# A change to a kernel

A Trainium2 kernel in Tile. Each change is traced through the code before it is run; then its result is given, and at the end why.

## The inputs

From the reference program:

~~~python
D_MODEL = 1024
BATCH = 1
SEQ = 256
DEPTH = 1
RET_HEADS = 4
RET_DK = 128
RET_DV = 256
RET_QK = RET_HEADS * RET_DK
RET_V = RET_HEADS * RET_DV
RET_CHUNK = 128
MOBA_HEADS = 8
MOBA_DH = 128
MOBA_W = MOBA_HEADS * MOBA_DH
MOBA_BLOCK = 256
MOBA_TOPK = 3
MOBA_QCHUNK = 16
IN_WIDTHS = (RET_QK, RET_QK, RET_V, RET_V, MOBA_W, MOBA_W, MOBA_W, MOBA_W, D_MODEL, D_MODEL)
D_IN = sum(IN_WIDTHS)
NORM_EPS = 1e-6
kernel_name = "hybrid_retention_moba_gated"
_drawn_inputs = setup_inputs
def setup_inputs(seed: int = 0) -> dict:
    key = jax.random.key(seed)
    ks = jax.random.split(key, 9)
    d = D_MODEL
    x = jax.random.normal(ks[0], (BATCH, SEQ, d), jnp.float32)
    ln_w = 1.0 + 0.02 * jax.random.normal(ks[1], (DEPTH, d), jnp.float32)
    w_in = jax.random.normal(ks[2], (DEPTH, d, D_IN), jnp.float32) * d ** -0.5
    ret_gn_w = 1.0 + 0.02 * jax.random.normal(ks[3], (DEPTH, RET_V), jnp.float32)
    w_ret_o = jax.random.normal(ks[4], (DEPTH, RET_V, d), jnp.float32) * RET_V ** -0.5
    w_moba_o = jax.random.normal(ks[5], (DEPTH, MOBA_W, d), jnp.float32) * MOBA_W ** -0.5
    w_out = jax.random.normal(ks[6], (DEPTH, d, d), jnp.float32) * d ** -0.5
    final_norm_w = 1.0 + 0.02 * jax.random.normal(ks[7], (d,), jnp.float32)
    return {"x": x, "ln_w": ln_w, "w_in": w_in, "ret_gn_w": ret_gn_w, "w_ret_o": w_ret_o,
            "w_moba_o": w_moba_o, "w_out": w_out, "final_norm_w": final_norm_w}
def setup_inputs(seed=0):
    import zlib
    import numpy as np
    out = dict(_drawn_inputs(seed))
    spreads = {}
    factors = {'ln_w': 3.913, 'ret_gn_w': 8.0, 'final_norm_w': 2.867}
    for name, (base, spread) in spreads.items():
        noise = np.random.default_rng([zlib.crc32(name.encode()), seed]).standard_normal(out[name].shape)
        drawn = base * np.exp(spread * noise) if base else spread * noise
        out[name] = __import__('jax').numpy.asarray(drawn.astype(out[name].dtype))
    for name, factor in factors.items():
        out[name] = (out[name] * factor).astype(out[name].dtype)
    return out
~~~

## The kernel

This version passes the check below.

~~~python
import math
from contextlib import ExitStack
import concourse.bass as bass
import concourse.tile as tile
from concourse import mybir
from concourse.masks import make_identity
from concourse._compat import with_exitstack
F32 = mybir.dt.float32
F32R = mybir.dt.float32r
AF = mybir.ActivationFunctionType
ALU = mybir.AluOpType
AX = mybir.AxisListType
P = 128
S = 256
D = 1024
KT = D // P
NT = S // P
GW = 512
EPS = 1e-6
RET_HEADS = 4
RET_DV = 256
MOBA_HEADS = 8
MASKED = -1e37
WARM = 5
MQ, MK, MV, MG = 3072, 4096, 5120, 6144
RQ, RK, RV, RG = 0, 512, 1024, 2048
GR, GM = 7168, 8192
@with_exitstack
def hybrid_kernel(ctx: ExitStack, tc, xT, x, w_in, gn_w, w_ret_o, w_moba_o, w_out, fn_w, decay, out):
    nc = tc.nc
    cst = ctx.enter_context(tc.tile_pool(name="cst", bufs=1))
    wp = ctx.enter_context(tc.tile_pool(name="wp", bufs=1))
    ac = ctx.enter_context(tc.tile_pool(name="ac", bufs=1))
    wk = ctx.enter_context(tc.tile_pool(name="wk", bufs=2))
    pm = ctx.enter_context(tc.tile_pool(name="pm", bufs=4, space=bass.MemoryType.PSUM))
    pa = ctx.enter_context(tc.tile_pool(name="pa", bufs=2, space=bass.MemoryType.PSUM))
    def win(c):
        return w_in[:, c:c + GW]
    groups = [
        (win(RV), "N"), (win(RV + GW), "N"), (win(RQ), "T"), (win(RK), "T"),
        (win(MQ), "T"), (win(MK), "T"), (win(MV), "N"),
        (win(MQ + GW), "T"), (win(MK + GW), "T"), (win(MV + GW), "N"),
        (win(RG), "N"), (win(RG + GW), "N"),
        (win(MG), "T"), (win(MG + GW), "T"),
        (win(GR), "T"), (win(GR + GW), "T"), (win(GM), "T"), (win(GM + GW), "T"),
        (w_ret_o[:, 0:GW], "T"), (w_ret_o[:, GW:], "T"),
        (w_moba_o[:, 0:GW], "T"), (w_moba_o[:, GW:], "T"),
        (w_out[:, 0:GW], "N"), (w_out[:, GW:], "N"),
    ]
    NG = len(groups)
    raw, wh, wl = {}, {}, {}
    def load(g, c):
        src = groups[g][0].rearrange("(k p) c -> p k c", p=P)
        t = wp.tile([P, 2, GW], F32, name="raw", tag="raw", bufs=6)
        raw[g, c] = t
        if g == 0:
            for j in range(2):
                k = 2 * c + j
                sx = slice(KT + k * S if k else 0, KT + (k + 1) * S)
                nc.sync.dma_start(xt[:, sx], xT[:, sx])
                for cs in cut(g, k):
                    nc.sync.dma_start(t[:, j, cs], src[:, k, cs])
        else:
            nc.sync.dma_start(t, src[:, 2 * c:2 * c + 2])
    def cut(g, k):
        return (slice(0, S), slice(S, GW)) if (g, k) == (0, 0) else (slice(0, GW),)
    def split(g, c):
        r = raw.pop((g, c))
        h = wp.tile([P, 2, GW], F32R, name="wh", tag="wh", bufs=8)
        l = wp.tile([P, 2, GW], F32R, name="wl", tag="wl", bufs=8)
        wh[g, c], wl[g, c] = h, l
        if g in (0, NG - 1):
            for j in range(2):
                if g == 0:
                    split_x(2 * c + j)
                for cs in cut(g, 2 * c + j):
                    nc.scalar.activation(h[:, j, cs], r[:, j, cs], AF.Copy)
                    nc.vector.tensor_sub(l[:, j, cs], r[:, j, cs], h[:, j, cs].bitcast(F32))
        else:
            nc.scalar.activation(h, r, AF.Copy)
            nc.vector.tensor_sub(l, r, h.bitcast(F32))
    nc.scalar.preload_act_table(AF.Sqrt)
    warm = cst.tile([P, GW], mybir.dt.bfloat16, name="warm")
    nc.vector.memset(warm, 0.0)
    pw = pa.tile([P, 512], F32, name="ps_s", tag="s")
    for i in range(WARM):
        nc.tensor.matmul(pw, warm[:, :P], warm, start=True, stop=True)
    xt = ac.tile([P, KT + KT * S], F32, name="xt", tag="big8")
    lnw = xt[:, :KT]
    gnw = cst.tile([P, KT], F32, name="gnw")
    for c in range(4):
        load(0, c)
    xn = ac.tile([P, NT, D], F32, name="xn", tag="xn")
    xr = x.rearrange("(t p) d -> p t d", p=P)
    for c in range(4):
        load(1, c)
        if c % 2:
            nc.sync.dma_start(xn[:, c // 2], xr[:, c // 2])
    dec = cst.tile([P, RET_HEADS, 3 * P], F32, name="dec")
    ident = cst.tile([P, P], F32, name="ident")
    make_identity(nc, ident)
    rel = cst.tile([P, 3 * P], F32, name="rel")
    for c0, w, base in ((0, P, 0), (P, S, P)):
        nc.gpsimd.iota(rel[:, c0:c0 + w], pattern=[[1, w]], base=-base, channel_multiplier=-1,
                       allow_small_or_imprecise_dtypes=True)
        nc.gpsimd.affine_select(rel[:, c0:c0 + w], rel[:, c0:c0 + w], pattern=[[-1, w]],
                                compare_op=ALU.is_ge, fill=MASKED, base=base, channel_multiplier=1)
    xs = ac.tile([P, KT, 2, S], F32R, name="xs", tag="xs")
    xh, xl = xs[:, :, 0], xs[:, :, 1]
    def split_x(k):
        xk = xt[:, KT + k * S:KT + (k + 1) * S]
        nc.scalar.activation(xh[:, k], xk, AF.Copy, scale=lnw[:, k:k + 1])
        nc.vector.scalar_tensor_tensor(xl[:, k], xk, lnw[:, k:k + 1], xh[:, k].bitcast(F32),
                                       op0=ALU.mult, op1=ALU.subtract)
    def rsqrt(y, a, tmp):
        nc.scalar.activation(tmp, a, AF.Sqrt)
        nc.vector.reciprocal(y, tmp)
        nc.vector.tensor_mul(tmp, y, y)
        nc.vector.tensor_mul(tmp, tmp, a)
        nc.vector.tensor_scalar(tmp, tmp, -0.5, 1.5, op0=ALU.mult, op1=ALU.add)
        nc.vector.tensor_mul(y, y, tmp)
    rs = cst.tile([P, NT], F32, name="rs")
    rsb = cst.tile([P, S], F32, name="rsb")
    rsq = cst.tile([P, S], F32, name="rsq")
    def x_stats():
        ss = cst.tile([P, NT], F32, name="ss")
        tmp = cst.tile([P, NT], F32, name="sst")
        for t in range(NT):
            nc.scalar.activation(reto[:, t], xn[:, t], AF.Square, accum_out=ss[:, t:t + 1])
        nc.vector.tensor_scalar(ss, ss, 1.0 / D, EPS, op0=ALU.mult, op1=ALU.add)
        rsqrt(rs, ss, tmp)
    def x_stats_t():
        ps = pa.tile([P, 512], F32, name="ps_s", tag="s")
        for t in range(NT):
            nc.tensor.matmul(ps[:, t * P:(t + 1) * P], rs[:, t:t + 1].to_broadcast([P, P]), ident,
                             start=True, stop=True)
        nc.vector.tensor_copy(rsb, ps[:, :S])
        nc.scalar.activation(rsq, ps[:, :S], AF.Copy, scale=1.0 / math.sqrt(P))
    def proj_n(g, ah, al, t, c0=0, n=GW):
        ps = pm.tile([P, GW], F32, name="ps_m", tag="m")[:, :n]
        sl = slice(t * P, (t + 1) * P)
        if g == 0:
            nc.tensor.matmul(ps, warm[:, :P], warm, start=True, stop=False)
        for k in range(KT):
            for cs in cut(g, k) if g == 0 else (slice(0, n),):
                h, l = (w[g, k // 2][:, k % 2, c0 + cs.start:c0 + cs.stop] for w in (wh, wl))
                nc.tensor.matmul(ps[:, cs], ah[:, k, sl], h, start=g > 0 and k == 0, stop=False)
                nc.tensor.matmul(ps[:, cs], ah[:, k, sl], l, start=False, stop=False)
                nc.tensor.matmul(ps[:, cs], al[:, k, sl], h, start=False, stop=k == KT - 1)
        return ps
    def proj_t(g, a, i):
        ps = pm.tile([P, 2, S], F32, name="ps_m", tag="m")
        cs = slice(i * P, (i + 1) * P)
        for k in range(KT):
            h, l = wh[g, k // 2][:, k % 2, cs], wl[g, k // 2][:, k % 2, cs]
            nc.tensor.matmul(ps, h, a(k), start=k == 0, stop=False)
            nc.tensor.matmul(ps[:, 0], l, a(k)[:, 0], start=False, stop=k == KT - 1)
        return ps
    qT, kT, V = {}, {}, {}
    oT = ac.tile([P, MOBA_HEADS, S], F32, name="oT", tag="oT")
    def new_qk(n):
        return ac.tile([P, 4, S], F32, name=n, tag="qk", bufs=4)
    def new_v(n, dt=F32):
        return ac.tile([P, GW], dt, name=n, tag="v", bufs=8)
    tS, PT = {}, {}
    def attn_scores(h):
        q, k, i = qT[h // 4], kT[h // 4], h % 4
        ps = pa.tile([P, 512], F32, name="ps_s", tag="s")
        nc.tensor.matmul(ps[:, 0:P], q[:, i, 0:P], k[:, i, 0:P], start=True, stop=True)
        nc.tensor.matmul(ps[:, P:3 * P], q[:, i, P:S], k[:, i, :], start=True, stop=True)
        s = wk.tile([P, 3 * P], F32, name="tS", tag="tS", bufs=3)
        st = wk.tile([P, 6], F32, name="st", tag="st", bufs=2)
        slope = 2.0 ** (-8.0 * (h + 1) / MOBA_HEADS)
        nc.vector.scalar_tensor_tensor(s, rel, slope, ps[:, :3 * P], op0=ALU.mult, op1=ALU.add)
        segs = (slice(0, P), slice(P, 3 * P))
        for j, sg in enumerate(segs):
            nc.vector.tensor_reduce(st[:, j:j + 1], s[:, sg], axis=AX.X, op=ALU.max, negate=True)
        for j, sg in enumerate(segs):
            nc.scalar.activation(s[:, sg], s[:, sg], AF.Exp, bias=st[:, j:j + 1],
                                 accum_out=st[:, 2 + j:3 + j])
        nc.vector.reciprocal(st[:, 4:6], st[:, 2:4])
        for j, sg in enumerate(segs):
            nc.vector.tensor_scalar_mul(s[:, sg], s[:, sg], st[:, 4 + j:5 + j])
        tS[h] = s
    def attn_transpose(h):
        s = tS.pop(h)
        ps = pa.tile([P, 512], F32, name="ps_t", tag="t", bufs=1)
        for j in range(3):
            nc.tensor.transpose(ps[:, j * P:(j + 1) * P], s[:, j * P:(j + 1) * P], ident)
        ph = wk.tile([P, 3 * P], F32R, name="ph", tag="ph", bufs=2)
        pl = wk.tile([P, 3 * P], F32R, name="pl", tag="pl", bufs=2)
        p1 = wk.tile([P, P], F32, name="p1", tag="p1", bufs=2)
        nc.scalar.activation(ph[:, :S], ps[:, :S], AF.Copy)
        nc.scalar.activation(p1, ps[:, S:3 * P], AF.Copy)
        nc.vector.tensor_sub(pl[:, :S], ps[:, :S], ph[:, :S].bitcast(F32))
        PT[h] = ph, pl, p1
    def attn_pv(h):
        (ph, pl, p1), (vh, vl, v1), i = PT.pop(h), V["m", h // 4], h % 4
        ps = pa.tile([P, 512], F32, name="ps_o", tag="o", bufs=1)
        cs = slice(i * P, (i + 1) * P)
        nc.tensor.matmul(ps[:, :S], vh[:, cs], ph[:, :S], start=True, stop=False)
        nc.tensor.matmul(ps[:, :S], vh[:, cs], pl[:, :S], start=False, stop=False)
        nc.tensor.matmul(ps[:, :S], vl[:, cs], ph[:, :S], start=False, stop=False)
        nc.tensor.matmul(ps[:, P:S], v1[:, cs], p1, start=False, stop=True)
        nc.scalar.activation(oT[:, h], ps[:, :S], AF.Copy)
    reto = ac.tile([P, NT, D], F32, name="reto", tag="reto")
    rgate = ac.tile([P, NT, D], F32, name="rgate", tag="rgate")
    gst = cst.tile([P, RET_HEADS * NT, 2], F32, name="gst")
    inn = {}
    def ret_scores(h):
        q, k = qT["r"], kT["r"]
        ps = pa.tile([P, 512], F32, name="ps_s", tag="s")
        nc.tensor.matmul(ps[:, 0:S], k[:, h, 0:P], q[:, h, :], start=True, stop=True)
        nc.tensor.matmul(ps[:, S:3 * P], k[:, h, P:S], q[:, h, P:S], start=True, stop=True)
        t = wk.tile([P, 3 * P], F32, name="inn", tag="tS", bufs=3)
        nc.vector.tensor_mul(t, ps[:, :3 * P], dec[:, h])
        th = wk.tile([P, 3 * P], F32R, name="ih", tag="ph", bufs=2)
        tl = wk.tile([P, 3 * P], F32R, name="il", tag="pl", bufs=2)
        nc.scalar.activation(th, t, AF.Copy)
        nc.vector.tensor_sub(tl, t, th.bitcast(F32))
        inn[h] = th, tl
    def ret_pv(h):
        (th, tl), v = inn.pop(h), V["r", h // 2]
        cs = slice((h % 2) * RET_DV, (h % 2 + 1) * RET_DV)
        ps = pa.tile([P, 2, RET_DV], F32, name="ps_o", tag="o", bufs=1)
        for n, pairs in ((0, ((0, 0),)), (1, ((0, 1), (1, 2)))):
            for m, seg in pairs:
                sg = slice(seg * P, (seg + 1) * P)
                (vh, vl), first, last = v[m], m == 0, m == pairs[-1][0]
                nc.tensor.matmul(ps[:, n], th[:, sg], vh[:, cs], start=first, stop=False)
                nc.tensor.matmul(ps[:, n], th[:, sg], vl[:, cs], start=False, stop=False)
                nc.tensor.matmul(ps[:, n], tl[:, sg], vh[:, cs], start=False, stop=last)
        b = wk.tile([P, NT, 6], F32, name="bst", tag="bst", bufs=2)
        for n in range(NT):
            nc.vector.bn_stats(b[:, n], ps[:, n])
        for n in range(NT):
            nc.vector.bn_aggr(gst[:, NT * h + n], b[:, n])
        nc.scalar.activation(reto[:, :, h * RET_DV:(h + 1) * RET_DV], ps, AF.Copy)
    def ret_norm():
        n = RET_HEADS * NT
        va = cst.tile([P, n], F32, name="va")
        rstd = cst.tile([P, n], F32, name="rstd")
        tmp = cst.tile([P, n], F32, name="vt")
        nc.vector.tensor_scalar(va, gst[:, :, 1], EPS, None, op0=ALU.add)
        rsqrt(rstd, va, tmp)
        for h in range(RET_HEADS):
            for t in range(NT):
                i = NT * h + t
                o = reto[:, t, h * RET_DV:(h + 1) * RET_DV]
                nc.vector.tensor_scalar(o, o, gst[:, i, 0:1], rstd[:, i:i + 1],
                                        op0=ALU.subtract, op1=ALU.mult)
    def ret_gate(t, c):
        o = reto[:, t, c * GW:(c + 1) * GW]
        nc.vector.tensor_mul(o, o, rgate[:, t, c * GW:(c + 1) * GW])
    rT = {}
    def ret_transpose(i):
        rT[i] = ac.tile([P, 2, 2, S], F32R, name="rT", tag="qk", bufs=4)
        ps = pa.tile([P, 2, S], F32, name="ps_t", tag="t", bufs=1)
        for j in range(2):
            k = 2 * i + j
            for t in range(NT):
                nc.tensor.transpose(ps[:, j, t * P:(t + 1) * P], reto[:, t, k * P:(k + 1) * P], ident)
        for j in range(2):
            k = 2 * i + j
            h, l = rT[i][:, j, 0], rT[i][:, j, 1]
            nc.scalar.activation(h, ps[:, j], AF.Copy, scale=gnw[:, k:k + 1])
            nc.vector.scalar_tensor_tensor(l, ps[:, j], gnw[:, k:k + 1], h.bitcast(F32),
                                           op0=ALU.mult, op1=ALU.subtract)
    G = {}
    mT = []
    yTh = yTl = None
    A = None
    def evac_t(g, i, ps):
        f = (i + 4) if g in (7, 8, 13, 15, 17, 19, 21) else i
        def scaled(out, w, eng=nc.gpsimd):
            nc.scalar.activation(out, ps[:, 1], AF.Copy)
            nc.vector.tensor_add(out, ps[:, 0], out)
            eng.tensor_mul(out, out, w)
        def tmp(n):
            return wk.tile([P, S], F32, name=n, tag=n, bufs=4)
        if g in (4, 7):
            scaled(qT[g // 7][:, i], rsq)
        elif g in (5, 8):
            scaled(kT[g // 8][:, i], rsb)
        elif g in (2, 3):
            scaled((qT if g == 2 else kT)["r"][:, i], rsb)
        elif g in (12, 13):
            z, sg = tmp("z"), wk.tile([P, S], F32, name="sg", tag="sg", bufs=2)
            scaled(z, rsb)
            nc.scalar.activation(sg, z, AF.Sigmoid)
            nc.vector.tensor_mul(z, z, sg)
            nc.vector.tensor_mul(oT[:, f], oT[:, f], z)
        elif g in (14, 15, 16, 17):
            z = tmp("z")
            scaled(z, rsb)
            if i % 2 == 0:
                gt = new_v("gt")
                G[g // 16, f], G[g // 16, f + 1] = gt[:, :S], gt[:, S:]
            nc.scalar.activation(G[g // 16, f], z, AF.Sigmoid)
        elif g in (18, 19):
            scaled(A[:, f], G[0, f])
        elif g in (20, 21):
            z = tmp("z")
            scaled(z, G[1, f], nc.vector)
            nc.vector.tensor_add(z, z, A[:, f])
            nc.scalar.activation(yTh[:, f], z, AF.Copy)
            nc.vector.tensor_sub(yTl[:, f], z, yTh[:, f].bitcast(F32))
    def evac_n(g, t, ps):
        r1 = rs[:, t:t + 1]
        def split_v():
            h, l = new_v("vh", F32R), new_v("vl", F32R)
            nc.scalar.activation(h, ps, AF.Copy, scale=r1)
            nc.vector.scalar_tensor_tensor(l, ps, r1, h.bitcast(F32), op0=ALU.mult, op1=ALU.subtract)
            return h, l
        if g in (6, 9):
            if t == 0:
                V["m", g // 9] = split_v()
            else:
                v1 = new_v("v1")
                nc.scalar.activation(v1, ps, AF.Copy, scale=r1)
                V["m", g // 9] += (v1,)
        elif g in (0, 1):
            V["r", g] = V.get(("r", g), ()) + (split_v(),)
        elif g in (10, 11):
            nc.scalar.activation(rgate[:, t, (g - 10) * GW:(g - 9) * GW], ps, AF.Copy, scale=r1)
    def ret_silu(t, c):
        z = rgate[:, t, c * GW:(c + 1) * GW]
        sg = wk.tile([P, GW], F32, name="sg", tag="sg", bufs=2)
        nc.scalar.activation(sg, z, AF.Sigmoid)
        nc.vector.tensor_mul(z, z, sg)
    fss = cst.tile([P, NT, 3], F32, name="fss")
    def unit(g, i):
        nonlocal A, yTh, yTl
        if i == 0:
            if g in (2, 4, 7):
                qT["r" if g == 2 else g // 7] = new_qk("qT")
            if g in (3, 5, 8):
                kT["r" if g == 3 else g // 8] = new_qk("kT")
            if g == 18:
                A = ac.tile([P, KT, S], F32, name="A", tag="rgate")
            if g == 20:
                yT = ac.tile([P, 2, KT, S], F32R, name="yT", tag="xs")
                yTh, yTl = yT[:, 0], yT[:, 1]
        if groups[g][1] == "N":
            evac_n(g, i, proj_n(g, xh, xl, i))
        else:
            if g < 18:
                a = lambda k: xs[:, k]
            elif g < 20:
                a = lambda k: rT[k // 2][:, k % 2]
            else:
                a = lambda k: mT[k // 4][:, k % 4]
            for f in (2 * i, 2 * i + 1):
                evac_t(g, f, proj_t(g, a, f))
    def moba_split():
        m0 = ac.tile([P, KT + KT * S], F32R, name="mT0", tag="big8")[:, KT:]
        m1 = ac.tile([P, 4, 2, S], F32R, name="mT1", tag="reto")
        mT.extend([m0.rearrange("p (k a s) -> p k a s", a=2, s=S), m1])
        for f in range(KT):
            h, l = mT[f // 4][:, f % 4, 0], mT[f // 4][:, f % 4, 1]
            nc.scalar.activation(h, oT[:, f], AF.Copy)
            nc.vector.tensor_sub(l, oT[:, f], h.bitcast(F32))
    for c in range(4):
        split(0, c)
    extra = {}
    def at(u, f, *a):
        extra.setdefault(u, []).append((f, a))
    for h in range(RET_HEADS):
        at(8 + h, ret_scores, h)
        at(9 + h, ret_pv, h)
    at(13, ret_norm)
    for h in range(MOBA_HEADS):
        u = (13 + h) if h < 4 else (18 + h - 4)
        at(u, attn_scores, h)
        at(u + 2, attn_transpose, h)
        at(u + 3, attn_pv, h)
    for t in range(NT):
        for c in range(2):
            at(24 + t, ret_silu, t, c)
            at(24 + t, ret_gate, t, c)
    for i in range(4):
        at(27 + 2 * i, ret_transpose, i)
    at(37, moba_split)
    nc.gpsimd.dma_start(gnw, gn_w)
    fnw = None
    for g in range(NG - 2):
        for i in range(2):
            u = 2 * g + i
            for c in (2 * i, 2 * i + 1):
                split(g + 1, c)
                if g + 2 < NG:
                    load(g + 2, c)
            if u == 0:
                x_stats()
                nc.sync.dma_start(dec, decay)
            if u == 2:
                x_stats_t()
            if u == 40:
                fnw = ac.tile([P, D], F32, name="fnw", tag="qk", bufs=4)
                nc.sync.dma_start(fnw, fn_w.to_broadcast([P, D]))
                nc.gpsimd.tensor_scalar_mul(fnw, fnw, 2.0)
            for f, a in extra.get(u, []):
                f(*a)
            unit(g, i)
    for c in range(4):
        split(NG - 1, c)
    r = ac.tile([P, NT, D], F32, name="r", tag="oT")
    sc = cst.tile([P, NT, 5], F32, name="sc")
    for t in range(NT):
        part, a, s, y, v = (sc[:, t, j:j + 1] for j in range(5))
        pieces = ((0, 512), (512, 1024)) if t == 0 else ((0, 512), (512, 768), (768, 1024))
        for j, (c0, c1) in enumerate(pieces):
            ps = proj_n(22 + c0 // GW, yTh, yTl, t, c0 % GW, c1 - c0)
            rr = r[:, t, c0:c1]
            last = j == len(pieces) - 1
            nc.vector.tensor_add(rr, ps, xn[:, t, c0:c1])
            sq = wk.tile([P, GW], F32, name="sq", tag="sg", bufs=2)
            ss = fss[:, t, j:j + 1]
            if last:
                nc.vector.scalar_tensor_tensor(sq[:, :c1 - c0], rr, 1.0, rr, op0=ALU.mult, op1=ALU.mult,
                                               accum_out=ss)
                nc.scalar.activation(s, ss, AF.Sqrt, scale=1.0 / D, bias=part)
                nc.vector.scalar_tensor_tensor(a, ss, 1.0 / D, part, op0=ALU.mult, op1=ALU.add)
            else:
                nc.scalar.activation(sq[:, :c1 - c0], rr, AF.Square, accum_out=ss)
            if j == 0:
                nc.vector.tensor_scalar(part, ss, 1.0 / D, EPS, op0=ALU.mult, op1=ALU.add)
            elif not last:
                nc.vector.scalar_tensor_tensor(part, ss, 1.0 / D, part, op0=ALU.mult, op1=ALU.add)
            (nc.gpsimd if last else nc.vector).tensor_mul(rr, rr, fnw[:, c0:c1])
        nc.vector.reciprocal(y, s)
        nc.vector.scalar_tensor_tensor(v, y, a, s, op0=ALU.mult, op1=ALU.add)
        nc.vector.reciprocal(y, v)
        rows = out[t * P:(t + 1) * P, :]
        for c0, c1, e in ((0, 384, 0), (384, 640, 1), (640, 1024, 0)):
            rr = r[:, t, c0:c1]
            if e:
                nc.scalar.activation(rr, rr, AF.Copy, scale=y)
                nc.scalar.dma_start(rows[:, c0:c1], rr)
            else:
                nc.vector.tensor_scalar_mul(rr, rr, y)
                nc.sync.dma_start(rows[:, c0:c1], rr)
def _decay_table(np):
    h = np.arange(RET_HEADS, dtype=np.float64)
    log_g = np.log1p(-np.exp2(-5.0 - h))
    n, m = np.arange(S)[None, :], np.arange(P)[:, None]
    rel = n - m
    d = np.where(rel[None] >= 0, np.exp(np.maximum(rel, 0)[None] * log_g[:, None, None]), 0.0)
    d = np.concatenate([d, d[:, :, :P]], axis=2) * P ** -0.5
    return np.ascontiguousarray(d.transpose(1, 0, 2).astype(np.float32))
def kernel(x, ln_w, w_in, ret_gn_w, w_ret_o, w_moba_o, w_out, final_norm_w):
    import numpy as np
    import concourse.bacc as bacc
    from concourse.bass_utils import run_bass_kernel_spmd
    def per_partition(a):
        return np.ascontiguousarray(np.asarray(a).reshape(KT, P).T)
    x2 = np.asarray(x).reshape(S, D)
    arrays = {
        "xT": np.concatenate([per_partition(ln_w), x2.T.reshape(KT, P, S).transpose(1, 0, 2).reshape(P, KT * S)],
                             axis=1),
        "x": np.ascontiguousarray(x2),
        "w_in": np.ascontiguousarray(np.asarray(w_in)[0]),
        "gn_w": per_partition(ret_gn_w),
        "w_ret_o": np.ascontiguousarray(np.asarray(w_ret_o)[0]),
        "w_moba_o": np.ascontiguousarray(np.asarray(w_moba_o)[0]),
        "w_out": np.ascontiguousarray(np.asarray(w_out)[0]),
        "fn_w": np.ascontiguousarray(np.asarray(final_norm_w).reshape(1, D)),
        "decay": _decay_table(np),
    }
    nc = bacc.Bacc("TRN2", target_bir_lowering=False, num_devices=1)
    args = [nc.dram_tensor(f"in_{n}", a.shape, F32, kind="ExternalInput").ap() for n, a in arrays.items()]
    o = nc.dram_tensor("out_0", (S, D), F32, kind="ExternalOutput").ap()
    with tile.TileContext(nc) as tc:
        hybrid_kernel(tc, *args, o)
    r = run_bass_kernel_spmd(nc, [{f"in_{n}": a for n, a in arrays.items()}], core_ids=[0])
    return r.results[0]["out_0"].reshape(1, S, D)
~~~

## The check

Each version is built for the chip and then run in the instruction-level simulator with its race detector on. The run must end, and the outputs must be finite and agree with the reference within bounds. A version can fail by a data race, a semaphore race, a deadlock, NaN or inf, wrong values, a read of memory that it has not written, or a refusal by the build. The simulator fills memory that was never written with NaN and refuses most reads of bytes that still belong to an earlier tile. Tile gives a tile its slot at its first write; tiles of one tag take their slots in the order in which the code first writes them, while other ready work may be reordered; a deadlock over slots is found when the kernel is built. The race detector takes semaphore waits and drains, with what follows from them, as order. Queue order serves between TensorE's matmuls and transposes, except in the row-tile case below; on another engine it does not order a compute instruction's write after an earlier compute instruction's read, whatever the distance. It also counts as data races, when nothing orders them, two engines on one PSUM bank and 32-partition quadrant, reads included; two matmuls from different row tiles of one tiling mode into one bank and quadrant; and two Pool instructions in which different Q7 cores both read or both write the same 16 partitions, the cores being counted from each operand's start partition. A wait on an engine's compute instruction covers its earlier compute instructions. Most reads of SBUF or PSUM bytes last written under another tensor's name are refused, padding included.

## Change 1, to the kernel above

~~~diff
--- before.py
+++ after.py
@@ -376,10 +376,10 @@
         at(u + 3, attn_pv, h)
     for t in range(NT):
         for c in range(2):
-            at(24 + t, ret_silu, t, c)
-            at(24 + t, ret_gate, t, c)
+            at(22 + t, ret_silu, t, c)
+            at(26 + t, ret_gate, t, c)
     for i in range(4):
-        at(27 + 2 * i, ret_transpose, i)
+        at(28 + 2 * i, ret_transpose, i)
     at(37, moba_split)
     nc.gpsimd.dma_start(gnw, gn_w)
     fnw = None
~~~

### Trace

1. The diff has two hunks' worth of lines in one place.
 - `ret_silu` moves from `24 + t` to `22 + t`. It touches `rgate[:, t, c*512:(c+1)*512]` and the tag `sg` (2 slots in `wk`).
 - `ret_gate` moves from `24 + t` to `26 + t`. It touches `reto` and `rgate`.
 - `ret_transpose(i)` moves from `27 + 2 * i` to `28 + 2 * i`. It touches `reto`, `gnw`, PSUM tag `t` (1 slot) and tag `qk` (4 slots).

2. Order inside one unit. The main loop sets `u = 2 * g + i`, runs `for f, a in extra.get(u, []): f(*a)`, and only then calls `unit(g, i)`. An extra at u is therefore traced before the projection of that same u.

3. Who writes `rgate`? Apart from the in-place `tensor_mul` of `ret_silu` itself, only `evac_n` for g 10 and 11: `nc.scalar.activation(rgate[:, t, (g - 10) * GW:(g - 9) * GW], ps, AF.Copy, scale=r1)`.
 - u=20 (g=10, t=0) writes t=0, columns 0:512.
 - u=21 (g=10, t=1) writes t=1, columns 0:512.
 - u=22 (g=11, t=0) writes t=0, columns 512:1024.
 - u=23 (g=11, t=1) writes t=1, columns 512:1024.

4. First trip of the moved silu: u=22, t=0, c=0. It reads `rgate[:, 0, 0:512]`, written at u=20. That read closes: the dependency is on a write already traced.

5. Second trip: u=22, t=0, c=1. Is `rgate[:, 0, 512:1024]` written yet? `nc.scalar.activation(sg, z, AF.Sigmoid)` reads it in the extras of u=22, while its only writer outside `ret_silu` belongs to `unit(11, 0)`, traced afterwards in the same u. At this point nothing has written those bytes. Tile orders accesses as traced, so it records the later evacuation as a write after this read and keeps it behind. No reordering can bring the writer forward.

6. Last two trips, u=23, t=1. c=0 reads columns 0:512 of t=1, written at u=21, which is sound. c=1 reads `rgate[:, 1, 512:1024]`, whose writer is `unit(11, 1)` of u=23, again later. Half of the four silu calls read too early.

7. Could another tile have left those bytes defined? `rgate` is the first tile of tag `rgate` with `bufs=1`; the only other one, `A`, comes at g=18. The slot is taken at u=20 and holds nothing older, and a partial write at u=20 and u=21 does not fill columns 512:1024. The bytes are therefore never-written memory, filled with NaN in the simulator.

8. What would follow if the read went through? `nc.vector.tensor_mul(z, z, sg)` would put NaN in `rgate`, then `evac_n` would overwrite the whole 512 columns with the raw `ps * r1`. `sg` is rewritten by its next user. The final output could thus be finite but wrong: `ret_gate` would multiply those columns by an ungated linear z instead of z·sigmoid(z). This value fault comes after the unwritten read.

9. `ret_gate` at u=26 and 27: `reto` was normalised by `ret_norm` at u=13, and both `rgate` halves are written by u=23. `A` takes the `rgate` slot at u=36, after these reads. Order closes.

10. `ret_transpose` at u=28, 30, 32, 34. It needs all of `reto` for both t; `ret_gate` for t=1 runs at u=27, so the first transpose is behind it. The last, at 34, precedes g=18 at u=36, which reads `rT[k // 2]`. `mT1` takes tag `reto` at u=37, after 34.

11. Tag `qk`, first-write order: qT r (u=4), kT r (6), qT0 (8), kT0 (10), qT1 (14), kT1 (16), rT0..rT3, fnw (40). rT0 and rT1 follow qT0 and kT0, last read by `attn_scores(3)` at u=16. rT2 and rT3 follow qT1 and kT1, last read by `attn_scores(7)` at u=21. `fnw` follows rT0, last read at u=39. No cycle arises.

12. PSUM tag `t`: `attn_transpose(7)` is at u=23, before the transposes at 28, and its readers are already traced. Tag `sg`: the silu uses at 22 and 23 precede the g=12 uses at 24; each sg is read immediately after its write. Pool sizes are unchanged, and no new operand kind or engine appears.

13. Weighing. Slots, banks and the later moves hold. The certain fault on every schedule is `ret_silu(0, 1)` at u=22 reading `rgate[:, 0, 512:1024]` before its first write, repeated for t=1 at u=23. Missing silu on half the retention gate comes behind it, and the NaN it meets on the way is the symptom of the same read. The forecast is a failure by reading memory never written.

Verdict before the run: it reads memory that it has not written, or goes out of bounds (chance of passing: 2 in 100).

### Result

The version read memory that it had not written, or went out of bounds.

~~~text
RuntimeError: Attempt to read data for sbuf tensor rgate_137 (id: 27) accessed memory that's uninitialized
~~~

## Trying a fix

Step 5 found this fault, and step 6 its twin at t=1. The message's `rgate_137` (id 27) is the tile `rgate`, and its uninitialized bytes are columns 512:1024, read under c=1. Those two calls need one unit more; the c=0 calls can stay.

~~~diff
--- before.py
+++ after.py
@@ -377,5 +377,5 @@
     for t in range(NT):
         for c in range(2):
-            at(22 + t, ret_silu, t, c)
+            at(22 + t + c, ret_silu, t, c)
             at(26 + t, ret_gate, t, c)
     for i in range(4):
~~~

Each silu call now follows its writer: c=0 at 22 and 23 after units 20 and 21, c=1 at 23 and 24 after units 22 and 23. The gates at 26 and 27 stay behind them. The `sg` use at 24 is traced before the one in `unit(12, 0)`, so slot order holds. The moved transposes keep their order before unit 36. The remaining risk is a fault hidden behind the first; a pass is likely. Chance of passing: 95 in 100.

The patched version passed the check.

The pass confirms that the patch cures the fault: the c=1 calls at 23 and 24 follow their writers, with no more order than needed. They give up one unit of the move yet stay one earlier than the original. The message itself gives no columns; "columns 512:1024" follows from the code. The gate and transpose moves passed only together with the patch, and the patched version was not run on a chip.

## Why change 1 failed

The deciding rule is that the trace order is the code's own: the loop runs `for f, a in extra.get(u, [])` before `unit(g, i)`, and Tile keeps a read ahead of a write that is traced later. Before the change, `24 + t` put every SiLU after all four `evac_n` writes of `rgate`. A chip would be harmed too: the later evacuation leaves the projection before SiLU for `ret_gate`; this follows from the code.

The trace in hindsight. The forecast was right. Step 5 decided it, on the order fixed in step 2 and the writers listed in step 3. The recount agrees: writers at u = 20 to 23, two of four SiLU calls too early, the transposes at 28, 30, 32 and 34, and `attn_scores(7)` at u = 21. The first result settles that a read of `rgate` is refused. The wrong values of step 8 were not seen in a run. The patched version keeps the gate and transpose moves, so its pass bears out the closings of steps 9 to 11; the `sg` order of step 12 was run only with the c=1 calls one unit later.

To carry over. When a scheduled helper is moved to an earlier unit, list the unit that writes each slice it reads, and check whether helpers run before or after the projection inside a unit; a helper placed at the number of the unit whose projection writes its input reads too early here, while a helper may share a number with another helper that is traced before it, as `ret_gate` did with `ret_silu` before the change.
